# A change to a kernel

A Trainium2 kernel in Tile for eight cores. Each change is traced through the code before it is run; then its result is given, and at the end why.

## The inputs

From the reference program:

~~~python
D_MODEL = 1024
BATCH = 1
SEQ = 512
DEPTH = 2
HEAD_DIM = 64
DIFF_HEADS = 4
DIFF_QK_W = DIFF_HEADS * 2 * HEAD_DIM
DIFF_V_W = DIFF_HEADS * 2 * HEAD_DIM
DIL_HEADS = 8
DIL_W = DIL_HEADS * HEAD_DIM
DIL_PATTERNS = ((128, 1), (512, 4), (2048, 16))
HGRN_HEADS = 4
HGRN_DK = 128
HGRN_DV = 128
HGRN_K_W = HGRN_HEADS * HGRN_DK
HGRN_V_W = HGRN_HEADS * HGRN_DV
HGRN_CHUNK = 64
N_BRANCH = 3
D_FF = 2816
Q_BLOCK = 128
NORM_EPS = 1e-6
N_ALIBI = DIFF_HEADS + DIL_HEADS
ALIBI_A_IDX = (0, 3, 6, 9)
ALIBI_B_IDX = (1, 2, 4, 5, 7, 8, 10, 11)
IN_SIZES = (DIFF_QK_W, DIFF_QK_W, DIFF_V_W, DIL_W, DIL_W, DIL_W,
            HGRN_K_W, HGRN_K_W, HGRN_K_W, HGRN_V_W, HGRN_V_W, N_BRANCH * D_MODEL)
D_IN = sum(IN_SIZES)
kernel_name = "hybrid_diffattn_dilated_hgrn2_gated_encoder"
_drawn_inputs = setup_float32
def setup_float32(seed: int = 0) -> dict:
    key = jax.random.key(0)
    ks = jax.random.split(key, 24)
    f32 = jnp.float32
    dense = lambda k, shape, fan_in: jax.random.normal(k, shape, f32) * fan_in ** -0.5
    gain = lambda k, shape: 1.0 + 0.02 * jax.random.normal(k, shape, f32)
    return {
        "x": jax.random.normal(ks[0], (BATCH, SEQ, D_MODEL), f32),
        "ffn1_norm": gain(ks[1], (DEPTH, D_MODEL)),
        "ffn1_w_gate": dense(ks[2], (DEPTH, D_MODEL, D_FF), D_MODEL),
        "ffn1_w_up": dense(ks[3], (DEPTH, D_MODEL, D_FF), D_MODEL),
        "ffn1_w_down": dense(ks[4], (DEPTH, D_FF, D_MODEL), D_FF),
        "mix_norm": gain(ks[5], (DEPTH, D_MODEL)),
        "w_in": dense(ks[6], (DEPTH, D_MODEL, D_IN), D_MODEL),
        "diff_lambda_q1": 0.1 * jax.random.normal(ks[7], (DEPTH, HEAD_DIM), f32),
        "diff_lambda_k1": 0.1 * jax.random.normal(ks[8], (DEPTH, HEAD_DIM), f32),
        "diff_lambda_q2": 0.1 * jax.random.normal(ks[9], (DEPTH, HEAD_DIM), f32),
        "diff_lambda_k2": 0.1 * jax.random.normal(ks[10], (DEPTH, HEAD_DIM), f32),
        "diff_subln": gain(ks[11], (DEPTH, 2 * HEAD_DIM)),
        "hgrn_lower_bounds": 0.1 * jax.random.normal(ks[12], (DEPTH, HGRN_K_W), f32),
        "hgrn_norm": gain(ks[13], (DEPTH, HGRN_DV)),
        "w_branch_a": dense(ks[14], (DEPTH, DIFF_V_W, D_MODEL), DIFF_V_W),
        "w_branch_b": dense(ks[15], (DEPTH, DIL_W, D_MODEL), DIL_W),
        "w_branch_c": dense(ks[16], (DEPTH, HGRN_V_W, D_MODEL), HGRN_V_W),
        "w_out": dense(ks[17], (DEPTH, D_MODEL, D_MODEL), D_MODEL),
        "ffn2_norm": gain(ks[18], (DEPTH, D_MODEL)),
        "ffn2_w_gate": dense(ks[19], (DEPTH, D_MODEL, D_FF), D_MODEL),
        "ffn2_w_up": dense(ks[20], (DEPTH, D_MODEL, D_FF), D_MODEL),
        "ffn2_w_down": dense(ks[21], (DEPTH, D_FF, D_MODEL), D_FF),
        "final_norm": gain(ks[22], (D_MODEL,)),
    }
def setup_float32(seed=0):
    import zlib
    import numpy as np
    out = dict(_drawn_inputs(seed))
    spreads = {}
    factors = {'ffn1_norm': 3.486,
     'diff_lambda_q2': 5.358,
     'diff_subln': 17.19,
     'hgrn_norm': 22.664,
     'ffn2_norm': 5.394,
     'final_norm': 7.98,
     'hgrn_lower_bounds': 3.149}
    for name, (base, spread) in spreads.items():
        noise = np.random.default_rng([zlib.crc32(name.encode()), seed]).standard_normal(out[name].shape)
        drawn = base * np.exp(spread * noise) if base else spread * noise
        out[name] = __import__('jax').numpy.asarray(drawn.astype(out[name].dtype))
    for name, factor in factors.items():
        out[name] = (out[name] * factor).astype(out[name].dtype)
    return out
def setup_inputs():
    return {k: jnp.asarray(v).astype(jnp.bfloat16) for k, v in setup_float32(0).items()}
~~~

## The kernel

This version passes the check below. Parts that the changes do not touch are left out, as marked.

~~~python
import numpy as np
import ml_dtypes
import concourse.bass as bass
from concourse import mybir
from concourse.libnrt import PhysicalAddress, get_dma_mask_from_physical, logical_to_physical_core_id
from concourse.masks import make_identity
BF = mybir.dt.bfloat16
F32 = mybir.dt.float32
F16 = mybir.dt.float16
ACT = mybir.ActivationFunctionType
OP = mybir.AluOpType
AX = mybir.AxisListType
GROUPS = [list(range(8))]
C8 = ("core_a", "core_b", "hbm")
EPS = 1e-6
PSCALE = 2.0 ** -6
PIN = 1
START = (4, 5, 7, 9)
GSTART = 6
LEVELS = (8, 16, 32, 64)
def input_shard_spec():
    cols = (None, None, C8)
    return {
        "ffn1_w_gate": cols, "ffn1_w_up": cols, "ffn1_w_down": (None, C8, None),
        "ffn2_w_gate": cols, "ffn2_w_up": cols, "ffn2_w_down": (None, C8, None),
        "w_branch_a": cols, "w_branch_b": cols, "w_branch_c": cols, "w_out": cols,
        "mix_norm": (None, C8), "ffn2_norm": (None, C8),
        "final_norm": (C8,),
        "hgrn_lower_bounds": (None, ("core_a", "core_b")),
    }
def _bias_tables():
# ... lines 32 to 37 left out
    for c in range(8):
# ... lines 39 to 44 left out
        tb[c] = np.where(cnt > 0, -sb[c] * d + np.log(np.maximum(cnt, 1)), -1e30)
    return ta, tb
def _decay_tables():
    u = np.arange(128)[:, None]
# ... lines 49 to 51 left out
    b = ((u > ref) & (u <= t)).astype(np.float32) - ((u > t) & (u <= ref))
    mq.append(b)
    mk.append(-b)
    mask.append(((u // 8 == t // 8) & (u <= t)).astype(np.float32))
# ... lines 56 to 66 left out
    one, ident = np.ones((128, 128), np.float32), np.eye(128, dtype=np.float32)
# ... lines 68 to 75 left out
def kernel(tc, ins, outs):
# ... lines 77 to 79 left out
    with ExitStack() as es:
# ... lines 81 to 83 left out
        tmp = es.enter_context(tc.sbuf_pool(name="tmp", bufs=2))
# ... lines 85 to 90 left out
        ORDER = ("H", "S", "H", "S", "H")
        BUFS = {"S": 2, "H": 3, "O": 1, "T": 1, "G": 1}
        def bank(tag, n=512, dt=F32):
            return psum.tile([128, n], dt, name="ps" + tag, tag=tag, bufs=BUFS[tag])
        def mm(n=512):
            cyc[0] += 1
            return bank(ORDER[cyc[0] % 5], n)
        def tr(n=512):
            return bank("T", n, BF)
        def sm(n):
            return bank("G", n)
        chain = []
        between = []
        NOSYNC = mybir.DependencyInfo(mybir.DependencyClass.NoSync, mybir.DependencyReason.DATA)
        SYNC = mybir.DependencyInfo(mybir.DependencyClass.Sync, mybir.DependencyReason.DATA)
        pending, emitted, enqueued, pump_on = [], [0], [0], [False]
        last_mm, first_mm, behind = [None], [None], [None]
        def emit(dst, src, depth, after=None):
            d = nc.sync.dma_start(out=dst, in_=src)
            if len(chain) >= depth:
                tc.add_manual_dep(d.ins, chain[-depth].ins.name, SYNC, reason="bounded DMA queue")
            if after is not None:
                tc.add_manual_dep(d.ins, after.ins.name, SYNC, reason="paced with the matmuls")
            chain.append(d)
            if between:
                between.pop(0)()
        def wload(dst, src, depth=3, parts=1, axis=1, paced=False):
            n = dst.shape[axis] // parts
            for i in range(parts):
                ix = [slice(None)] * len(dst.shape)
                ix[axis] = slice(i * n, (i + 1) * n)
                ix = tuple(ix)
                if paced:
                    pending.append((dst[ix], src[ix]))
                    enqueued[0] += 1
                else:
                    emit(dst[ix], src[ix], depth)
        def pump(n=1):
            for _ in range(n):
                if pending and pump_on[0]:
                    emit(*pending.pop(0), 3, last_mm[0])
                    emitted[0] += 1
        def need(mark_):
            while emitted[0] < mark_:
                emit(*pending.pop(0), 3)
                emitted[0] += 1
        def big(name):
            return act.tile([128, 8, 256], BF, name=name, tag="b4", bufs=8)
        def gather(dst, src, stream, pattern="R p f -> S p R f"):
            with tc.collective(replica_groups=GROUPS, shared_outs=[dst], sems=1, stream=stream) as cc:
                inc = cc.remote_dma_broadcast_einops(dst, src, remote_sem=cc.sems[0], repeat=pattern)
                cc.wait_inc(cc.sems[0], inc, acquire=[dst])
        class Exchange:
            def __init__(self, dst, src, stream, ready, beside, behind):
                self.dst, self.src, self.stream, self.steps = dst, src, stream, (ready, beside, behind)
            def start(self, *outs):
                ready, beside, behind = self.steps
                ready()
                dst, src = self.dst, self.src
                self.block = tc.collective(replica_groups=GROUPS, shared_outs=[dst, *outs], shared_ins=[src], sems=1 + len(outs),
                                           stream=self.stream)
                self.cc = self.block.__enter__()
                beside()
                inc = self.cc.remote_dma_broadcast_einops(dst, src, remote_sem=self.cc.sems[0], reduce="R p S f -> S p f", op=OP.add)
                behind()
                self.cc.wait_inc(self.cc.sems[0], inc, acquire=[dst], acquire_for_writing=[src])
            def __call__(self):
                return self.dst
        class Product:
            def __init__(self, fn):
                self.fn = fn
            def start(self, *outs):
                self.outs = outs
            def __call__(self):
                return self.fn()
        def pair_exchange(moves, stream):
            dsts = [d for d, _ in moves]
            with tc.collective(replica_groups=GROUPS, shared_outs=dsts, sems=1, stream=stream) as cc:
                for arm in tc.SwitchCoreId([mybir.EngineType.Pool], n=128):
                    other = logical_to_physical_core_id(arm.logical ^ 1, arm.node_id_4)
                    pa = PhysicalAddress.from_phys(other, node_id=arm.node_id_4)
                    mask = get_dma_mask_from_physical(int(arm) % 128, other)
                    for d, s in moves:
                        cc.remote_dma(d, s, remote_sem=cc.sems[0], pid=pa.pnc, routing_id=pa.rid, dma_engine_mask=mask)
                cc.wait_inc(cc.sems[0], len(moves) * bin(mask).count("1"), acquire=dsts)
        xs = [big("x0"), big("x1")]
        def xload(half):
            nc.sync.dma_start(out=xs[half][:].rearrange("p a b -> p (a b)").rearrange("p (j d) -> p j d", j=2),
                              in_=ins["x"][0, half * 256:(half + 1) * 256].rearrange("(j p) d -> p j d", p=128))
        xload(0)
        g8 = const.tile([8, 128], BF, name="g8")
        nc.sync.dma_start(out=g8[:], in_=ins["ffn1_norm"][0].rearrange("(k p) -> k p", p=128))
        vec_bf = const.tile([128, 16], BF, name="vec_bf")
        vec = const.tile([128, 16], F32, name="vec")
        cols = {}
        def vload(name, ap, w):
            i = sum(x[1] for x in cols.values())
            cols[name] = (i, w)
            between.append(lambda: nc.sync.dma_start(out=vec_bf[:, i:i + w], in_=ap, allow_slow_non_contiguous=True))
        ffn_w = {}
        def load_ffn(l, which, first=False):
            gu = wpool.tile([128, 8, 2, 352], BF, name="wgu", tag="wgu", bufs=2)
            d = wpool.tile([128, 3, 1024], BF, name="wd", tag="wd", bufs=2)
# ... lines 194 to 203 left out
        load_ffn(0, 1, first=True)
        xt = const.tile([128, 4, 128], BF, name="xt")
# ... lines 206 to 214 left out
        lamv = tmp.tile([128, 4, 2, 64], BF, name="lamv", tag="t1k", bufs=6)
# ... lines 216 to 218 left out
        lr = tmp.tile([128, 2, 128], BF, name="lbrow_b", tag="t1k", bufs=6)
        between.append(lambda: nc.sync.dma_start(
            out=lr[:], in_=ins["hgrn_lower_bounds"][:, :].unsqueeze(0).to_broadcast([128, 2, 128])))
        ident = const.tile([128, 128], BF, name="ident")
        make_identity(nc, ident[:])
        ident_f = const.tile([128, 128], F32, name="ident_f")
        nc.vector.tensor_copy(ident_f[:], ident[:])
        ident_h = const.tile([128, 128], F16, name="ident_h")
        nc.vector.tensor_copy(ident_h[:], ident[:])
        ones_b = const.tile([128, 1], BF, name="ones_b")
        nc.vector.memset(ones_b[:], 1.0)
        ones_f = const.tile([128, 128], F32, name="ones_f")
        nc.vector.memset(ones_f[:], 1.0)
        zeros = const.tile([128, 512], BF, name="zeros")
        nc.vector.memset(zeros[:], 0.0)
        nhalf = const.tile([128, 2], F32, name="nhalf")
        nc.vector.memset(nhalf[:], -0.5)
        def col(name, l=0):
            return vec[:, cols[name][0] + l:cols[name][0] + l + 1]
        h = const.tile([128, 512], F32, name="h")
        gain0 = const.tile([128, 8], F32, name="gain0")
        class Post:
            def __init__(self, gen, sent):
                self.gen, self.stage, self.wait, self.done, self.sent = gen, 0, next(gen), False, sent
            def step(self):
                try:
                    self.wait = next(self.gen)
                except StopIteration:
                    self.done = True
                self.stage += 1
            def upto(self, stage):
                while not self.done and self.stage < stage:
                    self.step()
        ET = mybir.EngineType
        ORDERED = {ET.PE, ET.DVE, ET.Activation, ET.Pool}
        region = []
        def ordered(on):
            if on:
                region.append(tc.manual_schedule(engines=ORDERED))
                region[-1].__enter__()
            else:
                region.pop().__exit__(None, None, None)
        def pin(i):
            if first_mm[0] is not None:
                tc.add_manual_dep(i.ins, first_mm[0].ins.name, NOSYNC, reason="after this point of the other half")
            return i
        def mark(i):
            last_mm[0] = i
            if behind[0] is not None:
                tc.add_manual_dep(i.ins, behind[0].ins.name, NOSYNC, reason="behind the other half's tail")
            return i
        posts = []
        def tick():
            pump()
            for p in list(posts):
                p.wait -= 1
                if p.wait <= 0 and not p.done:
                    p.step()
                if p.done:
                    posts.remove(p)
        def rstd(ssa, dst):
            t = tmp.tile([128, 2], F32, name="st")
            nc.vector.tensor_reduce(t[:], ssa.rearrange("p r j -> p j r"), AX.X, OP.add)
            t2 = tmp.tile([128, 2], F32, name="st2")
            nc.vector.tensor_scalar(t2[:], t[:], 1.0 / 1024, EPS, OP.mult, OP.add)
            nc.gpsimd.tensor_tensor(dst, t2[:], nhalf[:], OP.pow)
        def split(r):
            hl = tmp.tile([128, 2, 2], BF, name="hl")
            nc.gpsimd.tensor_copy(hl[:, 0], r)
            nc.gpsimd.tensor_tensor(hl[:, 1], r, hl[:, 0], OP.subtract)
            return hl
        def broadcast_rstd(half, Rb, hl):
            pR = mm(256)
            for j in range(2):
                for i in range(2):
                    nc.tensor.matmul(pR[:, j * 128:(j + 1) * 128], hl[:, i, j:j + 1].to_broadcast([128, 128]), ident[:],
                                     start=i == 0, stop=i == 1)
            nc.scalar.copy(Rb[:, half * 256:(half + 1) * 256], pR[:])
        def token_ssq(sq, dst):
            ps = sm(2)
            for j in range(2):
                pin(nc.tensor.matmul(ps[:, j:j + 1], sq[:, j * 128:(j + 1) * 128], ones_b[:], start=True, stop=True))
            nc.vector.tensor_copy(dst, ps[:])
        def add_half(half, ps, factor=0.5):
            hs = h[:, half * 256:(half + 1) * 256]
            nc.vector.scalar_tensor_tensor(hs, ps, factor, hs, OP.mult, OP.add)
        def gather_norm(src, U, ssa, hg, sq, half):
            ss = tmp.tile([128, 2], F32, name="ss")
            if isinstance(src, Product):
                src.block = tc.collective(replica_groups=GROUPS, shared_outs=[U, ssa], sems=2, stream=("u", half))
                src.cc = src.block.__enter__()
            cc = src.cc
            s0, s1 = cc.sems[-2], cc.sems[-1]
            n0 = cc.remote_dma_broadcast_einops(U, hg, remote_sem=s0, repeat="R p f -> S p R f")
            token_ssq(sq, ss[:])
            n1 = cc.remote_dma_broadcast_einops(ssa, ss[:], remote_sem=s1, repeat="R p f -> S p R f")
            cc.wait_inc(s0, n0, acquire=[U])
            cc.wait_inc(s1, n1, acquire=[ssa])
            src.block.__exit__(None, None, None)
        def residual(half, gain, first, src, factor):
            hs = h[:, half * 256:(half + 1) * 256]
            hb = act.tile([128, 4, 256], F32, name="hb", tag="b4", bufs=8)[:, 0]
            nc.scalar.activation(hb, hs, ACT.Copy, scale=gain)
            fg = tmp.tile([128, 1], F32, name="fg", tag="fg", bufs=4)
            nc.vector.tensor_scalar(fg[:], gain, factor, None, OP.mult)
            yield first
            ps = src()
            hg = tmp.tile([128, 256], BF, name="hg")
            sq = tmp.tile([128, 256], BF, name="sq")
            nc.vector.scalar_tensor_tensor(hg[:], ps, fg[:], hb, OP.mult, OP.add)
            yield 1
            add_half(half, ps, factor)
            nc.scalar.activation(sq[:], hs, ACT.Square)
            return hg, sq
        def norm_tail(half, gain, nt, first, src, factor, wait=2, rwait=1000):
            U, Rb, rtok = nt
            ssa = tmp.tile([128, 8, 2], F32, name="ssa")
            src.start(U[:, half], ssa[:])
            hg, sq = yield from residual(half, gain, first, src, factor)
            yield wait
            gather_norm(src, U[:, half], ssa[:], hg[:], sq, half)
            yield rwait
            rstd(ssa[:], rtok[:, 2 * half:2 * half + 2])
            if Rb is None:
                return
            hl = split(rtok[:, 2 * half:2 * half + 2])
            yield 1000
            broadcast_rstd(half, Rb, hl)
        def final_tail(half, first, src, factor):
            O = nfin[:, half]
            ssa = tmp.tile([128, 8, 2], F32, name="ssa")
            src.start(O, ssa[:])
            hg, sq = yield from residual(half, col("fin"), first, src, factor)
            fo = tmp.tile([128, 256], BF, name="fo")
            yield 2
            pt = tr(256)
            for j in range(2):
                nc.tensor.transpose(pt[:, j * 128:(j + 1) * 128], hg[:, j * 128:(j + 1) * 128], ident[:])
            nc.vector.tensor_copy(fo[:], pt[:])
            gather_norm(src, O, ssa[:], fo[:], sq, half)
            yield 1000
            rf = tmp.tile([128, 2], F32, name="rf")
            rstd(ssa[:], rf[:])
            res = big(f"res{half}")[:].rearrange("p a b -> p (a b)").rearrange("p (j r d) -> p j r d", j=2, r=8)
            src = O.rearrange("p r (j d) -> p j r d", j=2)
            rows = out[0, half * 256:(half + 1) * 256, :].rearrange("(j p) d -> p j d", p=128)
            nc.vector.tensor_scalar(res[:, 0], src[:, 0], rf[:, 0:1], None, OP.mult)
            nc.scalar.activation(res[:, 1, 5:8], src[:, 1, 5:8], ACT.Copy, scale=rf[:, 1:2])
            nc.sync.dma_start(out=rows[:, 0], in_=res[:, 0].rearrange("p r d -> p (r d)"))
            nc.vector.tensor_scalar(res[:, 1, 0:5], src[:, 1, 0:5], rf[:, 1:2], None, OP.mult)
            nc.scalar.dma_start(out=rows[:, 1], in_=res[:, 1].rearrange("p r d -> p (r d)"))
        def new_norm_tiles(rows=False):
            U = act.tile([128, 2, 8, 256], BF, name="U", tag="U", bufs=2)
            Rb = act.tile([128, 512], F32, name="Rb", tag="Rb", bufs=1) if rows else None
            rtok = act.tile([128, 4], F32, name="rtok", tag="rtok", bufs=2)
            return U, Rb, rtok
        def first_norm(half, nt):
            U, _, rtok = nt
            yield 2 * half
            if half == 0:
# ... lines 379 to 382 left out
            for k in range(8):
                pt = bank(("T", "G", "O")[k % 3] if half else ("T", "G", "S", "H", "O", "S", "H", "H")[k], 256, BF)
                for j in range(2):
                    nc.tensor.transpose(pt[:, j * 128:(j + 1) * 128], xv[:, j, k * 128:(k + 1) * 128], ident[:])
                if half == 0:
                    warm(1)
                if k % 2:
                    nc.scalar.activation(U[:, half, k, :], pt[:], ACT.Copy, scale=gain0[:, k:k + 1])
                else:
                    nc.vector.tensor_scalar(U[:, half, k, :], pt[:], gain0[:, k:k + 1], None, OP.mult)
            yield 1
            ss = tmp.tile([128, 2], F32, name="ss0")
            for j in range(2):
                junk = tmp.tile([128, 1024], BF, name="xsq", tag="sc", bufs=3)
                if j:
                    nc.scalar.activation(junk[:], xv[:, j], ACT.Square, accum_out=ss[:, j:j + 1])
                else:
                    nc.vector.tensor_tensor_reduce(junk[:], xv[:, j], xv[:, j], 1.0, 0.0, OP.mult, OP.add, ss[:, j:j + 1])
            t2 = tmp.tile([128, 2], F32, name="st2")
            nc.vector.tensor_scalar(t2[:], ss[:], 1.0 / 1024, EPS, OP.mult, OP.add)
            nc.gpsimd.tensor_tensor(rtok[:, 2 * half:2 * half + 2], t2[:], nhalf[:], OP.pow)
        def warm(n):
            for _ in range(n):
                pw = mm()
                pin(nc.tensor.matmul(pw[:], zeros[:, 0:128], zeros[:], start=True, stop=True))
        def own_residual():
            px = tr()
            for j in range(4):
                nc.tensor.transpose(px[:, j * 128:(j + 1) * 128], xt[:, j, :], ident[:])
            nc.vector.tensor_copy(h[:], px[:])
            nc.vector.tensor_copy(vec[:, 0:13], vec_bf[:, 0:13])
        def ffn(l, which, nt, prev, tail, extra=None, early=None):
            U, _, rtok = nt
            wgu, wd, mark_ = ffn_w[l, which]
            need(mark_)
            res = []
            for half in range(2):
                prev[half].upto(prev[half].sent)
                hT = tmp.tile([128, 3, 256], BF, name="hT", tag="hT", bufs=2)
                def group(j, i):
                    ps = mm(352)
                    for k in range(8):
                        mark(nc.tensor.matmul(ps[:], U[:, half, k, j * 128:(j + 1) * 128], wgu[:, k, i],
                                              start=k == 0, stop=k == 7))
                    return ps
                sa, ht = {}, {}
                def r(j):
                    return rtok[:, 2 * half + j:2 * half + j + 1]
                def silu(j, ps):
                    sa[j] = tmp.tile([128, 512], F32, name="fs", tag="sc", bufs=3)
                    nc.scalar.activation(sa[j][:, 0:352], ps[:], ACT.Silu, scale=r(j))
                def hidden(j, ps):
                    ht[j] = tmp.tile([128, 512], BF, name="ht", tag="w1k", bufs=6)
                    nc.vector.scalar_tensor_tensor(ht[j][:, 0:352], ps[:], r(j), sa[j][:, 0:352], OP.mult, OP.mult)
                def turn(j, copy):
                    pt = tr(384)
                    for m, rows in enumerate((128, 128, 96)):
                        nc.tensor.transpose(pt[:rows, m * 128:(m + 1) * 128], ht[j][:, m * 128:m * 128 + rows], ident[:])
                    js = slice(j * 128, (j + 1) * 128)
                    copy(hT[:, 0:2, js], pt[:, 0:256].rearrange("p (m t) -> p m t", m=2))
                    copy(hT[:96, 2, js], pt[:96, 256:384])
                g0 = group(0, 0)
                tick()
                u0 = group(0, 1)
                prev[half].upto(99)
                if extra and half == 1:
                    next(setup)
                silu(0, g0)
                hidden(0, u0)
                tick()
                g1 = group(1, 0)
                silu(1, g1)
                tick()
                turn(0, nc.vector.tensor_copy)
                u1 = group(1, 1)
                tick()
                hidden(1, u1)
                Pt = act.tile([128, 8, 256], F16, name="Pt", tag="b4", bufs=8)
                def down(ps, dd, j):
                    lo = dd % 2 * 256 + j * 128
                    for m, rows in enumerate((128, 128, 96)):
                        mark(nc.tensor.matmul(ps[:, lo:lo + 128], wd[:rows, m, dd * 128:(dd + 1) * 128],
                                              hT[:rows, m, j * 128:(j + 1) * 128], start=m == 0, stop=m == 2))
                def scaled(on_act, dst, ps):
                    if on_act:
                        nc.scalar.activation(dst, ps, ACT.Copy, scale=PSCALE)
                    else:
                        nc.vector.tensor_scalar(dst, ps, PSCALE, None, OP.mult)
                pd = [mm() for _ in range(5)]
                pd = [pd[i] for i in (0, 0, 1, 1, 2, 2, 3, 4)]
                for dd in range(8):
                    down(pd[dd], dd, 0)
                    if dd == 4:
                        turn(1, nc.scalar.copy)
                        tick()
                tick()
                for dd in range(8):
                    down(pd[dd], dd, 1)
                    if dd >= 6:
                        scaled(dd == 6, Pt[:, dd], pd[dd][:, dd % 2 * 256:dd % 2 * 256 + 256])
                    elif dd % 2:
                        scaled(dd != 3, Pt[:, dd - 1:dd + 1].rearrange("p a b -> p (a b)"), pd[dd][:])
                    if dd % 2:
                        tick()
                if extra and half == 0:
                    extra()
                Q = act.tile([128, 8, 256], F16, name="Q", tag="b4", bufs=8)[:, 0]
                other = res[0] if half else prev[1]
                def beside():
                    if early and half:
                        early()
                    else:
                        other.upto(other.sent + 1)
                src = Exchange(Q, Pt[:], ("a", half), lambda: other.upto(other.sent), beside, lambda: other.upto(other.sent + 1))
                p = Post(tail(half, *((5, src, 0.5 / PSCALE, 2) if half and which == 1 else (4, src, 0.5 / PSCALE))), 3)
                posts.append(p)
                res.append(p)
            return res
        def load_mixer(l, paced):
            w = ins["w_in"][l]
            W = {}
            def sec(dst, off):
                width = dst.shape[-1]
                wload(dst, w[:, bass.ds(off, width)].rearrange("(k p) c -> p k c", p=128), parts=2 if width == 128 else 1, paced=paced)
            def new(name, n):
                W[name] = wpool.tile([128, 8, n], BF, name="w_" + name)
                return W[name]
            hc = head * 128
            qk = new("bqk", 128)
# ... lines 512 to 525 left out
            for b in range(3):
                sec(g[:, :, b * 128:(b + 1) * 128], pid * 128 + 5632 + b * 1024)
            return W
        def load_branches(l, W):
            for nm in ("a", "c"):
                W["w" + nm] = wpool.tile([128, 4, 128], BF, name="w_br" + nm)
                wload(W["w" + nm][:], ins["w_branch_" + nm][l].rearrange("(k p) c -> p k c", p=128), paced=True)
            W["wb"] = wpool.tile([64, 8, 128], BF, name="w_brb")
            wload(W["wb"][:], ins["w_branch_b"][l].rearrange("(k p) c -> p k c", p=64), paced=True)
            W["wo"] = wpool.tile([128, 8, 128], BF, name="w_o")
            wload(W["wo"][:], ins["w_out"][l].rearrange("(k p) c -> p k c", p=128), parts=2, paced=True)
            W["mark"] = enqueued[0]
        T = {}
        def load_tables():
            ta, tb = _bias_tables()
            mats, masks = _decay_tables()
            def tab(name, arr, dt, idx, width):
                src = nc.inline_tensor(arr, name="tab_" + name)
                t = const.tile([128, width], dt, name="t_" + name)
                wload(t[:], src[bass.ds(idx, 1)].rearrange("o p c -> (o p) c"), parts=2)
                T[name] = t
            tab("mats", mats, F16, par, 32 * 128)
            tab("masks", masks, BF, 0, 10 * 128)
            tab("ta", ta, F32, pid, 768)
            tab("tb", tb, F32, pid, 896)
        LAM_INIT = [0.8 - 0.6 * float(np.exp(-0.3 * l)) for l in range(2)]
        def small_setup():
            v = nc.vector
            pr = tmp.tile([128, 2, 2, 64], F32, name="lampr", tag="t1k", bufs=6)
            for i in range(2):
                v.tensor_tensor(pr[:, i], lamv[:, 2 * i], lamv[:, 2 * i + 1], OP.mult)
            sums = const.tile([128, 4], F32, name="lamsum")
            v.tensor_reduce(sums[:], pr[:].rearrange("p i l d -> p (i l) d"), AX.X, OP.add)
            er = const.tile([128, 2, 129], F32, name="lbe")
            m = const.tile([128, 129], F32, name="lbm")
# ... lines 561 to 568 left out
            nlam = const.tile([128, 2], F32, name="nlam")
# ... lines 570 to 577 left out
            lb_row = const.tile([128, 128], F32, name="lb_row")
            v.tensor_tensor(lb_row[:], er[:, 1, 0:128], m[:, 0:128], OP.mult)
            omlb = const.tile([128, 1], F32, name="omlb")
# ... lines 581 to 583 left out
        setup = small_setup()
        def own_copy(nt, uo, h):
            nc.vector.tensor_copy(uo[:, :, h], nt[0][:, h, :, bass.ds(dpar * 128, 128)])
        def mixer(l, W, nt, uo, prev, tail):
            U, Rb, rtok = nt
            flat = lambda t: t.rearrange("p a b -> p (a b)")
            bqT = act.tile([64, 512], BF, name="bqT")
            bkT = act.tile([64, 512], BF, name="bkT")
            vd = act.tile([128, 4, 64], BF, name="vd")
            gT = act.tile([128, 3, 512], BF, name="gT")
            cqT = act.tile([128, 256], BF, name="cqT")
            aqT = act.tile([128, 256], BF, name="aqT")
            ro = act.tile([128, 2], F32, name="ro")
            Rbo = act.tile([128, 256], F32, name="Rbo")
            sog = act.tile([128, 2, 128], F32, name="sog")
            kvi = act.tile([128, 4, 3, 128], BF, name="kvi")
            akT = kvi[:, :, 0]
            gn = act.tile([128, 4, 4, 128], F16, name="gn")
# ... lines 602 to 623 left out
            def gate(half, b):
                hsl = slice(half * 256, (half + 1) * 256)
                ps = bank("G", 256) if half else mm(256)
                for k in range(8):
                    mark(nc.tensor.matmul(ps[:], W["gate"][:, k, b * 128:(b + 1) * 128], U[:, half, k, :],
                                          start=k == 0, stop=k == 7))
                yield
                nc.vector.tensor_tensor(gT[:, b, hsl], ps[:], Rb[:, hsl], OP.mult)
                yield
            def late_gate(b):
# ... lines 634 to 638 left out
                t = tmp.tile([128, 256], F32, name="lg", tag="t1k", bufs=6)
# ... lines 640 to 647 left out
            def own_half(h):
                hs = slice(h * 128, (h + 1) * 128)
                r = ro[:, h:h + 1]
                fall = act.tile([128, 3, 128], F32, name="fall", tag="fall", bufs=2)
# ... lines 652 to 683 left out
            def logs(h):
                fall = falls[h]
                gs, ns = flat(gn[:, 2 * h, 0:2]), flat(gn[:, 2 * h, 2:4])
                e = act.tile([128, 3, 128], F32, name="hg_e", tag="hg_e", bufs=1)
                b1 = act.tile([128, 3, 128], F32, name="hg_b1", tag="hg_b1", bufs=1)
# ... lines 689 to 701 left out
            def swap(h):
                pair_exchange([(flat(t[:, 2 * h + 1]), flat(t[:, 2 * h])) for t in (kvi, gn)], ("p", h))
            exps_done = []
            def exp(*args, **kw):
                exps_done.append(nc.scalar.activation(*args, **kw))
            def scores(q, kT, bias):
                ps = bank("S")
                mark(nc.tensor.matmul(ps[:], q, kT, start=True, stop=True))
                t = tmp.tile([128, 512], F32, name="sc", tag="sc", bufs=3)
                st = tmp.tile([128, 2], F32, name="sstat", tag="sstat", bufs=8)
                nc.vector.tensor_tensor_reduce(t[:], ps[:], bias, -1.0, 3e38, OP.add, OP.min, st[:, 0:1])
                return t, st
            def probs(t, st):
                P = tmp.tile([128, 512], BF, name="P", tag="w1k", bufs=6)
                exp(P[:], t[:], ACT.Exp, bias=st[:, 0:1], scale=-1.0, accum_out=st[:, 1:2])
                rl = tmp.tile([128, 1], F32, name="rl", tag="rl", bufs=8)
                nc.vector.reciprocal(rl[:], st[:, 1:2])
                return P, rl
            def transpose4(P):
                pt = tr()
                for kt in range(4):
                    mark(nc.tensor.transpose(pt[:, kt * 128:(kt + 1) * 128], P[:, kt * 128:(kt + 1) * 128], ident[:]))
                pT = tmp.tile([128, 4, 128], BF, name="pT", tag="pT", bufs=3)
                nc.scalar.copy(flat(pT[:]), pt[:])
                return pT
            def head_rstd(po):
                junk = tmp.tile([128, 128], BF, name="junk")
                ss = tmp.tile([128, 1], F32, name="hss", tag="hss", bufs=4)
                nc.scalar.activation(junk[:], po, ACT.Square, accum_out=ss[:])
                t2 = tmp.tile([128, 1], F32, name="ht2", tag="ht2", bufs=4)
                nc.vector.tensor_scalar(t2[:], ss[:], 1.0 / 128, EPS, OP.mult, OP.add)
                r = tmp.tile([128, 1], F32, name="hr", tag="hr", bufs=4)
                nc.gpsimd.tensor_tensor(r[:], t2[:], nhalf[:, 0:1], OP.pow)
                return r
            yac = [act.tile([128, 256], BF, name=f"yac{j}") for j in range(2)]
            yy = [big("yy0"), big("yy1")]
            def diff_stream(j):
# ... lines 739 to 745 left out
                c1 = tmp.tile([128, 1], F32, name="c1", tag="c1", bufs=4)
                nc.vector.tensor_tensor(c1[:], Ps[1][1][:], T["nlam"][:, l:l + 1], OP.mult)
                pd = tmp.tile([128, 512], BF, name="pd", tag="w1k", bufs=6)
# ... lines 749 to 757 left out
                on = tmp.tile([128, 128], BF, name="on")
# ... lines 759 to 763 left out
            ybT = act.tile([64, 512], BF, name="ybT")
            yb = [big("yb0"), big("yb1")]
            def dil_stream(i):
# ... lines 767 to 776 left out
                on = tmp.tile([128, 64], BF, name="onb")
# ... lines 778 to 786 left out
            PRE, SUF = (20, 21), (22, 23)
            Z0ONE, Z1ONE, Z0SUFB, Z1SUFF, Z0PREB, Z1PREF, Z0ID, Z1ID = range(24, 32)
            AF, AB, CF, CB, BF_, BB, DF, DB = range(8)
            KEYS = {
# ... lines 791 to 797 left out
            SOURCES = {0: (2, 3, 1), 1: (0, 1, 3)}
            def rec_stream(j):
                own = 4 * j
                cq4 = lambda n: cqT[:, j * 128:(j + 1) * 128].unsqueeze(1).to_broadcast([128, n, 128])
                def level(pq, pk, i, v, d):
                    sl = slice(i * 128, (i + 1) * 128)
                    mark(nc.tensor.matmul(pq[:, sl], g[own + d], mats[:, 2 * v + d], start=True, stop=True))
                    nc.tensor.matmul(pk[:, sl], g[own + d], mats[:, 10 + 2 * v + d], start=True, stop=False)
                    nc.tensor.matmul(pk[:, sl], nk[own + d], ident_h[:], start=False, stop=True)
                def exps(vs):
# ... lines 808 to 815 left out
                    qE = tmp.tile([128, 4, 128], BF, name="qE", tag="w1k", bufs=6)
                    kE = tmp.tile([128, 4, 128], BF, name="kE", tag="w1k", bufs=6)
# ... lines 818 to 821 left out
                Am = act.tile([128, 10, 128], BF, name="Am", tag="Am", bufs=2)
                Ax = act.tile([128, 3, 128], BF, name="Ax", tag="Ax", bufs=2)
# ... lines 824 to 826 left out
                for r in range(3):
# ... lines 828 to 837 left out
                    if r == 0:
                        cl = tmp.tile([128, 2, 128], F32, name="cl", tag="t1k", bufs=6)
# ... lines 840 to 849 left out
                kX = tmp.tile([128, 3, 128], BF, name="kX", tag="w1k", bufs=6)
# ... lines 851 to 863 left out
                on = tmp.tile([128, 128], BF, name="on")
# ... lines 865 to 886 left out
            M = [big("M0"), big("M1")]
            merged = [tmp.tile([128, 256], BF, name="mg") for _ in range(2)]
            def merge(half):
# ... lines 890 to 893 left out
                for b in (1, 0, 2):
# ... lines 895 to 903 left out
                    t = tmp.tile([128, 256], F32, name=f"mg{b}", tag="t1k", bufs=6)
# ... lines 905 to 913 left out
            def project(half):
                ps = bank("O", 256)
                for k in range(8):
                    pin(nc.tensor.matmul(ps[:], W["wo"][:, k, :], M[half][:, k, :], start=k == 0, stop=k == 7))
                return ps[:]
            def tanh(half):
                gs = gT[:, 0:2 + half, half * 256:(half + 1) * 256]
                return nc.scalar.activation(gs, gs, ACT.Tanh, scale=0.5)
# ... lines 922 to 956 left out
            def exchange_tile(j):
                gather(yy[j][:], yac[j][:], ("yy", j))
            def merge_first():
                list(merge(0))
                behind[0] = last_mm[0]
            def gates_late():
                for b in range(3):
                    yield from gate(1, b)
# ... lines 965 to 969 left out
            behind[0] = None
            ordered(True)
            pre = nc.scalar.preload_act_table_set("silu_and_others")
            for i in exps_done:
                tc.add_manual_dep(pre.ins, i.ins.name, NOSYNC, reason="one table switch")
            th = tanh(1)
            tc.add_manual_dep(th.ins, pre.ins.name, NOSYNC, reason="one table switch")
            pA = Post(tail(0, 0, Product(lambda: project(0)), 0.5, 0, 1), 3)
            pB = Post(tail(1, 2, Product(lambda: project(1)), 0.5, 2), 3)
            first_mm[0] = last_mm[0]
            warm(12)
            first_mm[0] = None
            pA.upto(2)
            mB = merge(1)
            next(mB)
            pA.upto(3)
            next(mB)
            next(mB)
            warm(6)
            if l == 0:
                next(setup)
            posts.append(pA)
            posts.append(pB)
            return [pA, pB]
        ordered(True)
        n0 = new_norm_tiles()
        prev = [Post(first_norm(half, n0), 1) for half in range(2)]
        warm(7)
        prev[0].upto(2)
        posts.append(prev[1])
        W = load_mixer(0, False)
        load_tables()
        load_branches(0, W)
        cur = n0
        nfin = None
        for l in range(2):
            nm = new_norm_tiles(True)
            uo = act.tile([128, 8, 2, 128], BF, name="uo")
            prev = ffn(l, 1, cur, prev, lambda half, *a: norm_tail(half, col("mix", l), nm, *a),
                       own_residual if l == 0 else None, lambda: own_copy(nm, uo, 0))
            if l == 0:
                load_ffn(0, 2)
            pump_on[0] = True
            load_ffn(1, l + 1)
            n2 = new_norm_tiles()
            prev = mixer(l, W, nm, uo, prev, lambda half, *a: norm_tail(half, col("ffn2", l), n2, *a))
            if l == 0:
                W = load_mixer(1, True)
                W["main"] = enqueued[0]
                load_branches(1, W)
                cur = new_norm_tiles()
                prev = ffn(l, 2, n2, prev, lambda half, *a: norm_tail(half, col("ffn1", 1), cur, *a))
            else:
                nfin = new_norm_tiles()[0]
                prev = ffn(l, 2, n2, prev, final_tail)
                prev[0].upto(99)
                warm(12)
                prev[1].upto(99)
        ordered(False)
~~~

## The check

Each version is built for the chip and then run in the instruction-level simulator with its race detector on. The run must end, and the outputs must be finite and agree with the reference within bounds. A version can fail by a data race, a semaphore race, a deadlock, NaN or inf, wrong values, a read of memory that it has not written, or a refusal by the build. The simulator fills memory that was never written with NaN and refuses most reads of bytes that still belong to an earlier tile. Tile gives a tile its slot at its first write; tiles of one tag take their slots in the order in which the code first writes them, while other ready work may be reordered; a deadlock over slots is found when the kernel is built.

## Change 1, to the kernel above

~~~diff
--- before.py
+++ after.py
@@ -15,7 +15,7 @@
 EPS = 1e-6
 PSCALE = 2.0 ** -6
 PIN = 1
-START = (4, 5, 7, 9)
+START = (4, 5, 5, 6)
 GSTART = 6
 LEVELS = (8, 16, 32, 64)
 def input_shard_spec():
@@ -154,6 +154,8 @@
                 inc = self.cc.remote_dma_broadcast_einops(dst, src, remote_sem=self.cc.sems[0], reduce="R p S f -> S p f", op=OP.add)
                 behind()
                 self.cc.wait_inc(self.cc.sems[0], inc, acquire=[dst], acquire_for_writing=[src])
+                if not outs:
+                    self.block.__exit__(None, None, None)
             def __call__(self):
                 return self.dst
         class Product:
@@ -276,12 +278,12 @@
                     p.step()
                 if p.done:
                     posts.remove(p)
-        def rstd(ssa, dst):
+        def rstd(ssa, dst, n=2):
             t = tmp.tile([128, 2], F32, name="st")
-            nc.vector.tensor_reduce(t[:], ssa.rearrange("p r j -> p j r"), AX.X, OP.add)
+            nc.vector.tensor_reduce(t[:, 0:n], ssa.rearrange("p r j -> p j r"), AX.X, OP.add)
             t2 = tmp.tile([128, 2], F32, name="st2")
-            nc.vector.tensor_scalar(t2[:], t[:], 1.0 / 1024, EPS, OP.mult, OP.add)
-            nc.gpsimd.tensor_tensor(dst, t2[:], nhalf[:], OP.pow)
+            nc.vector.tensor_scalar(t2[:, 0:n], t[:, 0:n], 1.0 / 1024, EPS, OP.mult, OP.add)
+            nc.gpsimd.tensor_tensor(dst, t2[:, 0:n], nhalf[:, 0:n], OP.pow)
         def split(r):
             hl = tmp.tile([128, 2, 2], BF, name="hl")
             nc.gpsimd.tensor_copy(hl[:, 0], r)
@@ -344,29 +346,49 @@
             hl = split(rtok[:, 2 * half:2 * half + 2])
             yield 1000
             broadcast_rstd(half, Rb, hl)
-        def final_tail(half, first, src, factor):
-            O = nfin[:, half]
-            ssa = tmp.tile([128, 8, 2], F32, name="ssa")
-            src.start(O, ssa[:])
-            hg, sq = yield from residual(half, col("fin"), first, src, factor)
-            fo = tmp.tile([128, 256], BF, name="fo")
-            yield 2
+        def final_part(t0, w, O, src, first, outs, send):
+            nb = w // 128
+            hs = h[:, t0:t0 + w]
+            src.start(*outs)
+            hb = act.tile([128, 4, 256], F32, name="hb", tag="b4", bufs=8)[:, 0, 0:w]
+            nc.scalar.activation(hb, hs, ACT.Copy, scale=col("fin"))
+            fg = tmp.tile([128, 1], F32, name="fg", tag="fg", bufs=4)
+            nc.vector.tensor_scalar(fg[:], col("fin"), 0.5 / PSCALE, None, OP.mult)
+            yield first
+            q = src()
+            send = send()
+            hg = tmp.tile([128, 256], BF, name="hg")
+            sq = tmp.tile([128, 256], BF, name="sq")
+            nc.vector.scalar_tensor_tensor(hg[:, 0:w], q, fg[:], hb, OP.mult, OP.add)
+            nc.vector.scalar_tensor_tensor(hs, q, 0.5 / PSCALE, hs, OP.mult, OP.add)
+            nc.scalar.activation(sq[:, 0:w], hs, ACT.Square)
+            yield 1
+            fo = fos[t0 // 128][:, 0:w + 2 * nb]
             pt = tr(256)
-            for j in range(2):
+            for j in range(nb):
                 nc.tensor.transpose(pt[:, j * 128:(j + 1) * 128], hg[:, j * 128:(j + 1) * 128], ident[:])
-            nc.vector.tensor_copy(fo[:], pt[:])
-            gather_norm(src, O, ssa[:], fo[:], sq, half)
+            ps = sm(2)
+            for j in range(nb):
+                nc.tensor.matmul(ps[:, j:j + 1], sq[:, j * 128:(j + 1) * 128], ones_b[:], start=True, stop=True)
+            nc.vector.tensor_copy(fo[:, 0:w], pt[:, 0:w])
+            nc.vector.tensor_copy(fo[:, w:].bitcast(F32), ps[:, 0:nb])
+            src, k, ends = send
+            s = src.cc.sems[k]
+            n = src.cc.remote_dma_broadcast_einops(O, fo, remote_sem=s, repeat="R p f -> S p R f")
+            src.cc.wait_inc(s, n, acquire=[O])
+            if ends:
+                src.block.__exit__(None, None, None)
             yield 1000
-            rf = tmp.tile([128, 2], F32, name="rf")
-            rstd(ssa[:], rf[:])
-            res = big(f"res{half}")[:].rearrange("p a b -> p (a b)").rearrange("p (j r d) -> p j r d", j=2, r=8)
-            src = O.rearrange("p r (j d) -> p j r d", j=2)
-            rows = out[0, half * 256:(half + 1) * 256, :].rearrange("(j p) d -> p j d", p=128)
-            nc.vector.tensor_scalar(res[:, 0], src[:, 0], rf[:, 0:1], None, OP.mult)
-            nc.scalar.activation(res[:, 1, 5:8], src[:, 1, 5:8], ACT.Copy, scale=rf[:, 1:2])
-            nc.sync.dma_start(out=rows[:, 0], in_=res[:, 0].rearrange("p r d -> p (r d)"))
-            nc.vector.tensor_scalar(res[:, 1, 0:5], src[:, 1, 0:5], rf[:, 1:2], None, OP.mult)
-            nc.scalar.dma_start(out=rows[:, 1], in_=res[:, 1].rearrange("p r d -> p (r d)"))
+            rf = tmp.tile([128, 2], F32, name="rf", bufs=3)
+            rstd(O[:, :, w:].bitcast(F32), rf[:, 0:nb], nb)
+            yield 1000
+            for j in range(nb):
+                res = act.tile([128, 8, 256], BF, name="res", tag="b4", bufs=8)[:, 0:4].rearrange("p a b -> p (a b)")
+                res = res.rearrange("p (r d) -> p r d", r=8)
+                part = O[:, :, j * 128:(j + 1) * 128]
+                nc.vector.tensor_scalar(res[:, 0:5], part[:, 0:5], rf[:, j:j + 1], None, OP.mult)
+                nc.scalar.activation(res[:, 5:8], part[:, 5:8], ACT.Copy, scale=rf[:, j:j + 1])
+                nc.sync.dma_start(out=out[0, t0 + j * 128:t0 + (j + 1) * 128, :], in_=res.rearrange("p r d -> p (r d)"))
         def new_norm_tiles(rows=False):
             U = act.tile([128, 2, 8, 256], BF, name="U", tag="U", bufs=2)
             Rb = act.tile([128, 512], F32, name="Rb", tag="Rb", bufs=1) if rows else None
@@ -411,7 +433,7 @@
                 nc.tensor.transpose(px[:, j * 128:(j + 1) * 128], xt[:, j, :], ident[:])
             nc.vector.tensor_copy(h[:], px[:])
             nc.vector.tensor_copy(vec[:, 0:13], vec_bf[:, 0:13])
-        def ffn(l, which, nt, prev, tail, extra=None, early=None):
+        def ffn(l, which, nt, prev, tail, extra=None, early=None, last=None):
             U, _, rtok = nt
             wgu, wd, mark_ = ffn_w[l, which]
             need(mark_)
@@ -468,6 +490,28 @@
                         nc.scalar.activation(dst, ps, ACT.Copy, scale=PSCALE)
                     else:
                         nc.vector.tensor_scalar(dst, ps, PSCALE, None, OP.mult)
+                if last and half:
+                    Pj = Pt[:].rearrange("p a b -> p (a b)").rearrange("p (j s t) -> p j s t", j=2, s=8)
+                    Q = act.tile([128, 8, 256], F16, name="Q", tag="b4", bufs=8)
+                    for j in range(2):
+                        pj = [mm() for _ in range(2)]
+                        for dd in range(8):
+                            lo = dd % 4 * 128
+                            for m, rows in enumerate((128, 128, 96)):
+                                mark(nc.tensor.matmul(pj[dd // 4][:, lo:lo + 128], wd[:rows, m, dd * 128:(dd + 1) * 128],
+                                                      hT[:rows, m, j * 128:(j + 1) * 128], start=m == 0, stop=m == 2))
+                            if dd == 4 and j == 0:
+                                turn(1, nc.scalar.copy)
+                            if dd % 4 == 3:
+                                flat = Pj[:, j, dd - 3:dd + 1].rearrange("p a b -> p (a b)")
+                                scaled(False, flat[:, 0:256], pj[dd // 4][:, 0:256])
+                                scaled(True, flat[:, 256:512], pj[dd // 4][:, 256:512])
+                                tick()
+                        src = Exchange(Q[:, j, 0:128], Pj[:, j], ("a", 1 - j), *[lambda: res[0].upto(2)] * 3)
+                        res.append(Post(last(1 + j, src, 1000), 1))
+                        if j == 0:
+                            tick()
+                    continue
                 pd = [mm() for _ in range(5)]
                 pd = [pd[i] for i in (0, 0, 1, 1, 2, 2, 3, 4)]
                 for dd in range(8):
@@ -494,7 +538,7 @@
                     else:
                         other.upto(other.sent + 1)
                 src = Exchange(Q, Pt[:], ("a", half), lambda: other.upto(other.sent), beside, lambda: other.upto(other.sent + 1))
-                p = Post(tail(half, *((5, src, 0.5 / PSCALE, 2) if half and which == 1 else (4, src, 0.5 / PSCALE))), 3)
+                p = Post(last(0, src, 4) if last else tail(half, *((5, src, 0.5 / PSCALE, 2) if half and which == 1 else (4, src, 0.5 / PSCALE))), 3)
                 posts.append(p)
                 res.append(p)
             return res
@@ -1001,7 +1045,7 @@
         load_tables()
         load_branches(0, W)
         cur = n0
-        nfin = None
+        fos = {}
         for l in range(2):
             nm = new_norm_tiles(True)
             uo = act.tile([128, 8, 2, 128], BF, name="uo")
@@ -1020,9 +1064,21 @@
                 cur = new_norm_tiles()
                 prev = ffn(l, 2, n2, prev, lambda half, *a: norm_tail(half, col("ffn1", 1), cur, *a))
             else:
-                nfin = new_norm_tiles()[0]
-                prev = ffn(l, 2, n2, prev, final_tail)
-                prev[0].upto(99)
-                warm(12)
-                prev[1].upto(99)
+                flat = [act.tile([128, 2, 8, 256], BF, name="U", tag="U", bufs=2)[:].rearrange("p h a b -> p (h a b)"),
+                        big("O1")[:].rearrange("p a b -> p (a b)"), big("O2")[:].rearrange("p a b -> p (a b)")]
+                finals = [o[:, 0:8 * w].rearrange("p (r f) -> p r f", r=8) for o, w in zip(flat, (260, 130, 130))]
+                fos = {k: tmp.tile([128, 260], BF, name=f"fo{k}", bufs=1) for k in (0, 2, 3)}
+                srcs = []
+                def last(part, src, first):
+                    srcs.append(src)
+                    return final_part((0, 256, 384)[part], (256, 128, 128)[part], finals[part], src, first,
+                                      ((finals[0],), (), finals[1:])[part], lambda: (srcs[part and 2], part or 1, part != 1))
+                first, one, two = ffn(l, 2, n2, prev, None, last=last)
+                first.upto(3)
+                warm(6)
+                one.upto(2)
+                first.upto(99)
+                two.upto(2)
+                one.upto(99)
+                two.upto(99)
         ordered(False)
~~~

### Trace

1. Diff in order.
   - `START` goes from `(4, 5, 7, 9)` to `(4, 5, 5, 6)`. Its user is in a part left out.
   - `Exchange.start` exits its block itself when `outs` is empty.
   - `rstd` takes a width `n`.
   - `final_part` replaces `final_tail`. It touches PSUM tags T and G, tags b4, `fg`, `rf`, `hg`, `sq`, and the `fos` tiles.
   - `ffn` gains `last`. Its second half is cut into two 128-token pieces over PSUM S/H banks, one `Pt` and one `Q`.
   - The main loop builds `finals` (260, 130, 130 wide), `fos` and `srcs`, with a new closing order.

2. `START`. Two starts move from 7 and 9 to 5 and 6. The consumer (`run` and its neighbours) is left out, so whether an earlier start moves a reader before its producer cannot be decided. It stays open and is not counted as a fault.

3. Names and indices. `last(part, src, first)` appends to `srcs` when called, and the generator body runs at `next(gen)` in `Post.__init__`. Is `srcs[2]` present when part 1 calls `send()`? That call sits after `yield first`. Parts 1 and 2 are put in `res` but not in `posts`, so no tick steps them. The first step of part 1 is `one.upto(2)`, after `ffn` returned with three sources. Part 0 gets `(srcs[0], 1, True)`, part 1 `(srcs[2], 1, False)`, part 2 `(srcs[2], 2, True)`. Semaphore counts are `1 + len(outs)`: 2, 1, 3. Index 1 of 2 and indices 1 and 2 of 3 exist.

4. Blocks and streams. Half 0 uses `("a", 0)`, piece j=0 `("a", 1)`, piece j=1 `("a", 0)` again. Is the first `("a", 0)` block still open then? Part 0's steps: stage 1 ends at `yield 1`, and stage 2 sends `fo`, waits and runs `src.block.__exit__`. The `ready` of both pieces is `res[0].upto(2)`, run before `tc.collective(`. The block is therefore closed. Part 1's block closes inside `start` after its only wait, and its `dst` was acquired. Part 2's block closes at `two.upto(2)`, after part 1's send and wait on `sems[1]` and its own on `sems[2]`. Each increment stream has its own semaphore, and every remote target (`Q[:, j, 0:128]`, O1, O2) is declared in the block that writes it.

5. Cross-core order. Each core issues: exchange 0, send O0, exchange 1, exchange 2, send O1, send O2, each with its wait directly after its send. All cores run the same order, so every wait depends on a send that peers issue without needing anything later. No cycle appears.

6. Pieces of half 1. `pj` is two banks. For j=0, dd=0: columns 0:128, start at m=0, stop at m=2. dd=3: columns 384:512, then both copies. dd=4 goes to `pj[1]` column 0. dd=7 ends. Does a later start spoil an earlier group in the bank? The Trainium skill's page on PSUM says the first-matmul flag clears bits over the bank, not data, and earlier groups are complete. `hT` for j=1 is written by `turn(1, ...)` at dd=4 of j=0, before j=1 matmuls; j=0 was turned before. DVE and ACT read one bank, columns 0:256 and 256:512. The skill calls two engines on one bank and quadrant a collision, and Tile orders such a pair within one tensor. Closed.

7. Layout. `Pj` is [128, 2, 8, 128]: 2 x 8 x 128 = 2048 elements, all of `Pt`. Chunk s = dd goes to core S, giving `Q[:, j, 0:128]` as 128 model columns by 128 tokens. `h` slices start at 256 and 384, matching j. The scale is `PSCALE` in and `0.5 / PSCALE` out. `hg` uses the old `hs` through `hb`, taken before the update.

8. Packed send. `fo` has w + 2·nb columns: 260 or 130. The fp32 view starts at byte 512 or 256, a multiple of 4. In O the row pitch is 520 or 260 bytes, with the view at +512 or +256, also multiples of 4; as fp32 the pitch is 130 or 65. Sizes: 8·260 = 2080 ≤ 4096 and 8·130 = 1040 ≤ 2048. Writers: `fo[:, 0:w]` from `pt[:, 0:w]`, the rest from `ps[:, 0:nb]`. Every sent byte is written. `fos[t0 // 128]` asks keys 0, 2, 3, which exist.

9. Does the low half of an fp32 sum, carried as bf16, look like NaN? Its bits can: a half-word with all exponent bits set is possible among some 4096 sums. The copy has one dtype on both sides, so bytes move unchanged, and the only arithmetic reader is `rstd` through `bitcast(F32)`, whose values are finite. Only a finiteness check on the DMA's bf16 view could object, and no printed line shows one. It remains a small risk.

10. `rstd` with n=1 or 2: `t[:, 0:n]`, `t2[:, 0:n]` and `nhalf[:, 0:n]` agree with [128, 8, n] reduced over r. GpSimd reads SBUF only. `rf[:, j:j+1]` reads j < nb, all written.

11. b4 slots (8). First writes in order: Pt0, Q0, hb0, Pt1, Q1, hb1, O1, O2, hb2, then four `res`. Nine before the first `res`: does it lock? `res[0].upto(2)` precedes Q1's first write and contains the last reads of Q0 and hb0; Pt0 is done after exchange 0. So at hb2 the live ones are Pt1, Q1, hb1, O1, O2, hb2: six. `one.upto(2)` then ends hb1, and part 0's two `res` make seven at most. `two.upto(2)` ends hb2 and Q1 before the third and fourth `res`. Every release lies earlier in code order than the write needing it.

12. PSUM T and G, one slot each: order is part 0, `turn(1)` and parts 1, 2, each evacuated by a copy placed directly after. When ticks step part 0 between matmuls, it takes T and G, not S/H, so `pj` is not disturbed. The warm matmuls use unread S/H tiles.

13. Output. `res` is [128, 8, 128]; r 0:5 by DVE, 5:8 by ACT, all eight written before the DMA. Rows `t0 + j * 128` cover 0, 128, 256, 384. Space: `fos` adds 3 x 520 = 1560 bytes before padding and the old `fo` (2 x 512) goes; growth is small.

14. Weighing. No printed line yields a certain fault. The riskiest new access is the read of O1 and O2 through the block opened by part 2; `src.cc.wait_inc(s, n, acquire=[O])` on separate semaphores closes it. Open items are the unseen use of `START` and the bf16 carriage of fp32 bits. The forecast is that the version passes.

Verdict before the run: it passes the check (chance of passing: 71 in 100).

### Result

The version produced NaN or inf.

~~~text
concourse.bass_interp.WorkerFailure: Worker process crashed during simulation: 1 (exit code 1), 2 (exit code 1), 4 (exit code 1), 5 (exit code 1), 6 (exit code 1)
Worker 1 raised bass_rust.NonfiniteError: fo0_4209 has 1 nan elements, 0.0030048076923076925%
(The other workers' errors are in this exception's `raised`, and on stderr.)
~~~

## Trying a fix

Step 9: `fo0` is 128 × 260 bf16, and one of 33280 elements is the printed 0.0030048 percent. `fo[:, w:].bitcast(F32)` sets it off. The repair can send genuine bf16 numbers; a high part and remainder do so in all three `fo` tiles.

~~~diff
--- before.py
+++ after.py
@@ -372,5 +372,6 @@
                 nc.tensor.matmul(ps[:, j:j + 1], sq[:, j * 128:(j + 1) * 128], ones_b[:], start=True, stop=True)
             nc.vector.tensor_copy(fo[:, 0:w], pt[:, 0:w])
-            nc.vector.tensor_copy(fo[:, w:].bitcast(F32), ps[:, 0:nb])
+            nc.vector.tensor_copy(fo[:, w:w + nb], ps[:, 0:nb])
+            nc.vector.tensor_tensor(fo[:, w + nb:w + 2 * nb], ps[:, 0:nb], fo[:, w:w + nb], OP.subtract)
             src, k, ends = send
             s = src.cc.sems[k]
@@ -381,5 +382,7 @@
             yield 1000
             rf = tmp.tile([128, 2], F32, name="rf", bufs=3)
-            rstd(O[:, :, w:].bitcast(F32), rf[:, 0:nb], nb)
+            hilo = tmp.tile([128, 4], F32, name="hilo")
+            nc.vector.tensor_reduce(hilo[:, 0:2 * nb], O[:, :, w:w + 2 * nb].rearrange("p r j -> p j r"), AX.X, OP.add)
+            rstd(hilo[:, 0:2 * nb].rearrange("p (r j) -> p r j", r=2), rf[:, 0:nb], nb)
             yield 1000
             for j in range(nb):
~~~

Both halves are now rounded finite numbers, so no sent element can be NaN. The widths 260 and 130 stay. `hilo` adds two small slots, and `rstd` adds its two groups. About 16 significant bits of each sum survive, ample for a norm. The main new risk is the mixed-dtype subtract or reduce; a race or a value fault later in the closing order could also have been hidden, since the simulation stopped at a send. Chance of passing: 82 in 100.

The patched version passed the check.

The run confirms that the patched version passes; it was not run on a chip. The patch cures the fault that the check reported: every sent element is now a bf16 number in its own right. It gives up the exact fp32 sum and adds a subtract and a reduce, with no added ordering between the cores. The forecast says that the simulation "stopped at a send"; the message names no instruction. `fo2` and `fo3` share the mended lines.

## Why change 1 failed

Where the finite check tests an operand that an instruction or a DMA reads, it does so in the dtype of the view through which it is read; the broadcast reads `fo` with no bitcast, so each 16-bit element is tested as bf16. Before the change the sums had their own `ssa` tile, declared `F32`, and their own broadcast, so no fp32 half was read as bf16.

On a chip the same bytes would arrive and `rstd` would read proper fp32, so only the checker objects.

The trace in hindsight. Step 9 asked the right question, "does the low half of an fp32 sum, carried as bf16, look like NaN?", and granted that "Its bits can". It then closed on "no printed line shows one", although the check as described lists "NaN or inf" among the ways to fail, apart from its demand that the outputs be finite. It never turned its own "4096 sums" into odds. A low half reads as NaN or inf when its bits 14 to 7 are all ones, which for evenly spread bits is 1 in 256. `fo0` on eight cores holds 2048 sums, so about eight hits were to be expected, and failure was near certain once the send's bf16 read of `fo` is checked; "a small risk" was the wrong weight. The declaration `tmp.tile([128, 260], BF, name=f"fo{k}", bufs=1)` and the send of `fo` without a bitcast showed before the run which halves of the sums written through `.bitcast(F32)` would be read as bf16; the printed message confirms that such a read is checked. Step 14 then named O1 and O2 as the riskiest access and left this among its "Open items".

Steps 4 and 5 also treat `wait_inc` as a wait in program order. It only declares a count, and this core's later uses of the acquired buffers are held (later writes only, for `acquire_for_writing`). Step 4 also counts `Q[:, j, 0:128]` among the remote targets. A broadcast with `reduce=` is a read: each core pulls its slice from the peers' sources into its own `Q`, so the remote operand is `Pj[:, j]`, declared in `shared_ins=[src]`, and the semaphore counts the peers' reads of it. Neither point decided this result, and the patched version passed with those lines unchanged.

To carry over. When a change packs fp32 values into a bf16 tile through `bitcast`, check the raw halves under the dtype of each view through which an instruction or a DMA reads them (the declared dtype only where that read takes no bitcast) and count how many there are: about 1 in 256 evenly spread low halves reads as NaN or inf.
